# A change to a kernel

A Trainium2 kernel in Tile. Each change is traced through the code before it is run; then its result is given, and at the end why.

## The inputs

From the reference program:

~~~python
D_MODEL = 1024
BATCH = 1
SEQ = 1024
DEPTH = 1
DEC_BATCH = 1
DEC_SEQ = 32
PAST_LEN = 128
CHUNK = 64
N_PAST_CHUNKS = 8
ATT_HEADS = 8
ATT_HEAD_DIM = 64
ATT_WIDTH = ATT_HEADS * ATT_HEAD_DIM
MAX_REL = 256
REL_SIZE = MAX_REL + CHUNK
M_HEADS = 4
M_HEAD_DIM = 128
M_WIDTH = M_HEADS * M_HEAD_DIM
CONV_W = 4
D_FF = -(-8 * D_MODEL // (3 * 256)) * 256
IN_WIDTH = 3 * ATT_WIDTH + 4 * M_WIDTH + 2 * M_HEADS + 2 * D_MODEL
EPS = 1e-6
NEG = -1e30
kernel_name = 'hybrid_stream_bandattn_mlstm_step'
_drawn_inputs = setup_inputs
def setup_inputs(seed: int = 0) -> dict:
    key = jax.random.key(seed)
    ks = jax.random.split(key, 32)
    f32 = jnp.float32
    D = D_MODEL
    def nrm(k, shape, scale):
        return jax.random.normal(k, shape, f32) * scale
    pc = min(N_PAST_CHUNKS * CHUNK, PAST_LEN)
    b_if = jnp.concatenate([
        nrm(ks[14], (DEPTH, M_HEADS), 0.1),
        jnp.linspace(3.0, 6.0, M_HEADS, dtype=f32)[None, :] + nrm(ks[15], (DEPTH, M_HEADS), 0.1),
    ], axis=-1)
    return {
        'x_prompt': nrm(ks[0], (BATCH, SEQ, D), 1.0),
        'x_sample': nrm(ks[1], (DEC_BATCH, DEC_SEQ, D), 1.0),
        'cache_k': nrm(ks[2], (DEPTH, DEC_BATCH, pc, ATT_HEADS, ATT_HEAD_DIM), 1.0),
        'cache_v': nrm(ks[3], (DEPTH, DEC_BATCH, pc, ATT_HEADS, ATT_HEAD_DIM), 1.0),
        'state_conv': nrm(ks[4], (DEPTH, DEC_BATCH, CONV_W - 1, 2 * M_WIDTH), 1.0),
        'state_C': nrm(ks[5], (DEPTH, DEC_BATCH, M_HEADS, M_HEAD_DIM, M_HEAD_DIM), 1.0),
        'state_n': nrm(ks[6], (DEPTH, DEC_BATCH, M_HEADS, M_HEAD_DIM), 1.0),
        'state_m': nrm(ks[7], (DEPTH, DEC_BATCH, M_HEADS), 1.0),
        'c_prompt': nrm(ks[8], (BATCH, D), 1.0),
        'c_sample': nrm(ks[9], (DEC_BATCH, D), 1.0),
        'w_ada': nrm(ks[10], (DEPTH, D, 6 * D), 0.5 * D ** -0.5),
        'b_ada': nrm(ks[11], (DEPTH, 6 * D), 0.02),
        'g_mix': 1.0 + nrm(ks[12], (DEPTH, D), 0.02),
        'w_in': nrm(ks[13], (DEPTH, D, IN_WIDTH), D ** -0.5),
        'b_if': b_if,
        'conv_w': nrm(ks[16], (DEPTH, CONV_W, 2 * M_WIDTH), CONV_W ** -0.5),
        'conv_b': nrm(ks[17], (DEPTH, 2 * M_WIDTH), 0.02),
        'rel_bias': nrm(ks[18], (DEPTH, ATT_HEADS, REL_SIZE), 0.5),
        'mh_gain': 1.0 + nrm(ks[19], (DEPTH, M_WIDTH), 0.02),
        'w_br_att': nrm(ks[20], (DEPTH, ATT_WIDTH, D), ATT_WIDTH ** -0.5),
        'w_br_mlstm': nrm(ks[21], (DEPTH, M_WIDTH, D), M_WIDTH ** -0.5),
        'w_out': nrm(ks[22], (DEPTH, D, D), D ** -0.5),
        'g_ffn': 1.0 + nrm(ks[23], (DEPTH, D), 0.02),
        'w_gate_up': nrm(ks[24], (DEPTH, D, 2 * D_FF), D ** -0.5),
        'w_down': nrm(ks[25], (DEPTH, D_FF, D), D_FF ** -0.5),
        'g_final': 1.0 + nrm(ks[26], (D,), 0.02),
    }
def setup_inputs(seed=0):
    import zlib
    import numpy as np
    out = dict(_drawn_inputs(seed))
    spreads = {}
    factors = {'cache_k': 3.1, 'rel_bias': 4.908, 'mh_gain': 28.668, 'g_ffn': 8.0, 'g_final': 7.47}
    for name, (base, spread) in spreads.items():
        noise = np.random.default_rng([zlib.crc32(name.encode()), seed]).standard_normal(out[name].shape)
        drawn = base * np.exp(spread * noise) if base else spread * noise
        out[name] = jnp.asarray(drawn.astype(out[name].dtype))
    for name, factor in factors.items():
        out[name] = (out[name] * factor).astype(out[name].dtype)
    return out
~~~

## The kernel

This version passes the check below. Parts that the changes do not touch are left out, as marked.

~~~python
from contextlib import ExitStack
import concourse.bass as bass
import concourse.tile as tile
from concourse import mybir
from concourse.masks import make_identity
from concourse._compat import with_exitstack
F32 = mybir.dt.float32
F32R = mybir.dt.float32r
BF16 = mybir.dt.bfloat16
AF = mybir.ActivationFunctionType
ALU = mybir.AluOpType
ENG = mybir.EngineType
PSUM = bass.MemoryType.PSUM
DRAM = bass.MemoryType.DRAM
P = 128
D = 1024
S = 1024
TS = 32
T = S + TS
NT = 352
TILES = [(0, NT), (NT, 2 * NT), (2 * NT, 3 * NT)]
KD = D // P
H = 8
DH = 64
MH = 4
DFF = 2816
NF = DFF // P
EPS = 1e-6
# ... lines 29 to 34 stand in the diff
R_ADA, R_GMIX, R_GFFN, R_GAIN, R_CW, R_CB, R_C = 0, 48, 56, 64, 68, 100, 108
PASSES = ((0, 0), (1, 0), (0, 1))
def col_segments(lo, hi):
    out = []
    if lo < S:
        out.append((0, lo, min(hi, S)))
    if hi > S:
        out.append((1, max(lo, S), hi))
    return out
class Weights:
    def __init__(self):
        self.blocks = []
        self.loaded = self.split_n = self.done = 0
        self.ahead = 2
    def add(self, block):
        self.blocks.append(block)
    def advance(self):
        blocks = self.blocks
        n = len(blocks)
# ... lines 54 to 60 stand in the diff
            elif self.loaded < min(n, self.split_n + 3):
                x = blocks[self.loaded]
                x[3] = x[0]()
                self.loaded += 1
            else:
                return
    def use(self, w):
        self.advance()
        assert any(w is x for x in self.blocks[self.done:self.split_n])
        return w[3]
    def used(self, w):
        w[2] -= 1
class Side:
    def __init__(self):
        self.jobs = []
        self.later = []
    def start(self, gen, steps, ticks, delay=0):
        job = [gen, steps / ticks, -delay * steps / ticks]
        self.jobs.append(job)
        return job
    def step(self, job):
        try:
            next(job[0])
            return True
        except StopIteration:
            self.jobs.remove(job)
            return False
    def tick(self):
        for job in list(self.jobs):
            job[2] += job[1]
            while job[2] >= 1.0 and job in self.jobs:
                job[2] -= 1.0
                self.step(job)
    def drain(self, job):
        while job in self.jobs:
            self.step(job)
    def flush(self, n=1 << 30):
        while self.later and n:
            self.later.pop(0)()
            n -= 1
@with_exitstack
def hybrid_stream_step(
    ctx: ExitStack,
# ... lines 104 to 106 left out
    mh_gain, w_br_att, w_br_mlstm, w_out, g_ffn, w_gate_up, w_down, g_final,
# ... lines 108 to 110 left out
):
    nc = tc.nc
    dbg = dbg or {}
    pe, act, dve, pool, sp = nc.tensor, nc.scalar, nc.vector, nc.gpsimd, nc.sync
    xp, xs_in = x_prompt[0], x_sample[0]
    w_in, w_ada, w_out, w_down = w_in[0], w_ada[0], w_out[0], w_down[0]
    w_bra, w_brm, w_gu = w_br_att[0], w_br_mlstm[0], w_gate_up[0]
    cp = ctx.enter_context(tc.tile_pool(name="const", bufs=1))
    slots = ctx.enter_context(tc.tile_pool(name="slots", bufs=16))
    wraw = ctx.enter_context(tc.tile_pool(name="wraw", bufs=3))
# ... lines 121 to 128 stand in the diff
    def nm(s):
        uid[0] += 1
        return f"{s}_{uid[0]}"
    def slot(shape, dt=F32):
        return slots.tile(shape, dt, tag="s", name=nm("s"))
    def tmpt(shape=(P, T), dt=F32):
        return tmp.tile(list(shape), dt, tag="t", name=nm("t"))
    def mmt():
        return mm.tile([P, 512], F32, tag="mm", name=nm("mm"))
    def ps_s():
        return ps.tile([P, 1024], F32, tag="S", name=nm("psS"))
    def ps_t():
        return ps.tile([P, 1024], F32, tag="PT", name=nm("psT"))
    def ps_v():
        return ps.tile([P, 512], F32, tag="pv", name=nm("psV"))
    def f(ap):
        return ap.bitcast(F32)
    side = Side()
    W = Weights()
# ... lines 148 to 153 left out
    prow = tmpt((P, P))
# ... lines 155 to 164 left out
    for i in range(KD):
        if i % 2 == 0:
            xt = slot([P, 2, D])
# ... lines 168 to 171 left out
    xsm = slot([TS, D])
# ... lines 173 to 179 left out
    def param_cols():
        pt = ps_v()
        pe.transpose(pt[:, :NR], prow[:NR], ident[:NR, :NR])
        dve.tensor_copy(cols, pt[:, :NR])
        act.activation(csil, cols[:, R_C:R_C + 16].rearrange("p (c k) -> p c k", c=2), AF.Silu)
# ... lines 185 to 190 left out
    def bcast_cols(dst, col, widths, base):
        at, i = base, 0
# ... lines 193 to 217 left out
    def square_sum(i):
        n = P if i < 8 else TS
        src = xtok[i] if i < 8 else xsm
# ... lines 221 to 223 left out
        pt = mmt()
# ... lines 225 to 236 left out
        pt = mmt()
# ... lines 238 to 254 left out
    def first_ada():
        for k in range(KD):
# ... lines 257 to 271 left out
            elif k > 1:
                for j in ((0,), (1,), (), (), (2, 3), (4,))[k - 2]:
                    normalised(j)
                if k == 5:
                    W.advance()
    sh1 = cp.tile([P, 2, KD], F32, name="sh1")
    s1 = cp.tile([P, 2, KD], F32, name="s1")
    def first_mod():
        arow = slot([4, 2048])
        act.activation(arow[:, :1024], psA[0][:4], AF.Copy)
        dve.tensor_copy(arow[:, 1024:], psA[1][:4])
        pt = ps_v()
# ... lines 284 to 286 left out
        for i, x in enumerate((sh1, s1)):
            bs = slice(8 * i, 8 * i + 8)
            dve.tensor_tensor(x, p3[:, 0:2, bs], bc2(cols[:, R_ADA + 8 * i:R_ADA + 8 * i + 8]), op=ALU.add)
            dve.tensor_tensor(x, p3[:, 2:4, bs], x, op=ALU.add)
        dve.tensor_scalar(s1, s1, 1.0, None, op0=ALU.add)
        dve.tensor_tensor(s1, s1, bc2(cols[:, R_GMIX:R_GMIX + 8]), op=ALU.mult)
    hs = []
    def first_h(j):
        h = slot([P, 2, T], F32R)
        hp = tmpt()
        for c, a, b in col_segments(0, T):
            act.activation(h[:, 0, a:b], xns[j][:, a:b], AF.Identity, bias=sh1[:, c, j:j + 1],
                           scale=s1[:, c, j:j + 1])
            pool.tensor_scalar(hp[:, a:b], xns[j][:, a:b], s1[:, c, j:j + 1], sh1[:, c, j:j + 1],
                               op0=ALU.mult, op1=ALU.add)
        dve.tensor_tensor(h[:, 1], hp, f(h[:, 0]), op=ALU.subtract)
        hs.append(h)
    def wsplit_tile():
        return wsp.tile([P, 2, 4, P], F32R, tag="wsp", name=nm("wsp"))
    def split_to(dst, src):
        act.activation(dst[:, 0], src, AF.Copy)
        dve.tensor_tensor(dst[:, 1], src, f(dst[:, 0]), op=ALU.subtract)
    def weight(parts, nk, uses=3, home=None):
        def load():
            raw = wraw.tile([P, KD, P], F32, tag="wraw", name=nm("wraw"))
            k = 0
            for src in parts:
                n = src.shape[0] // P
                sp.dma_start(raw[:, k:k + n], src.rearrange("(k p) c -> p k c", p=P))
                k += n
            return raw
        def split(raw):
            if home is slots:
                t = slot([P, 2, KD, P], F32R)
                wt = [t[:, :, :4], t[:, :, 4:]]
            else:
                wt = [wsplit_tile() for _ in range(0, nk, 4)]
            for i, t in enumerate(wt):
# ... lines 325 to 331 stand in the diff
        n = len(xt)
        for k in range(n):
            for q, (a, b) in enumerate(PASSES):
                pe.matmul(pt[:, :hi - lo], wt[(w0 + k) // 4][:, a, (w0 + k) % 4], xt[k][:, b, lo:hi],
                          start=(k == 0 and q == 0), stop=(k == n - 1 and q == 2))
            if k % 2 == 0 and k:
                side.flush(1)
            if k % 2 == 1:
                side.tick()
        if last:
            W.used(w)
        return pt[:, :hi - lo]
    def first_units(w):
        wt = W.use(w)
        pts = [mmt() for _ in TILES]
        for k in range(KD):
# ... lines 348 to 350 left out
            for pt, (lo, hi) in zip(pts, TILES):
                for q, (a, b) in enumerate(PASSES):
                    pe.matmul(pt[:, :hi - lo], wt[k // 4][:, a, k % 4], hs[k][:, b, lo:hi],
                              start=(k == 0 and q == 0), stop=(k == KD - 1 and q == 2))
        for _ in TILES:
            W.used(w)
        return [pt[:, :hi - lo] for pt, (lo, hi) in zip(pts, TILES)]
    gp_cm = tc.tile_pool(name="gates", bufs=1)
    gp = gp_cm.__enter__()
    att_cm = tc.tile_pool(name="att", bufs=2)
    ap_ = att_cm.__enter__()
    ya_d = dr.tile([4, P, T], F32, name="ya_d")
    rb_d = dr.tile([H, P, FLEN], F32, name="rb_d")
    g_d = dr.tile([16, P, T], F32, name="g_d")
    m_d = dr.tile([NC, P], F32, name="m_d")
    def w_cols(c0):
        return weight([w_in[:, c0:c0 + P]], KD)
    plan = []
    att_q, att_k, att_v, vst_t, kf_t, vf_t = {}, {}, {}, {}, {}, {}
    def k_block(hp):
        w = w_cols(KA + hp * P)
        def run():
            kt = att_k[hp] = slot([P, 2, T], F32R)
            kf = ap_.tile([P, T - 512], F32, tag="kf", name=nm("kf"), bufs=1)
            first = first_units(w) if hp == 0 else None
            for t, (lo, hi) in enumerate(TILES):
                pt = first[t] if hp == 0 else unit(w, 0, hs, lo, hi)
                split_to(kt[:, :, lo:hi], pt)
                a = max(lo, 512)
                if a < hi:
                    act.activation(kf[:, a - 512:hi - 512], pt[:, a - lo:], AF.Copy)
            W.advance()
            side.later += [lambda: None, lambda: k_tail(hp, kf), lambda: sample_tail(kf[:, 512:], new_k_s, hp)]
# ... lines 384 to 386 left out
        pt = mmt()
# ... lines 388 to 391 left out
        pt = mmt()
# ... lines 393 to 412 left out
    def split_heads(dst, src, eng=None):
        hi, lo = (dst[:, :, :, 0], dst[:, :, :, 1]) if len(dst.shape) == 5 else (dst[:, :, 0], dst[:, :, 1])
# ... lines 415 to 418 left out
        dve.tensor_tensor(lo, src, f(hi), op=ALU.subtract)
    def v_tail(hp, vf, g):
        if g == 0:
            att_v[hp] = slot([P, KD, 2, 2, DH], F32R)
        pt = mmt()
        for i in range(4):
            c0 = (g * 4 + i) * P
# ... lines 426 to 448 left out
    def gate_block(g, j):
        w = w_cols((GA, GM)[g] + j * P)
        def run():
            raw = tmpt()
# ... lines 453 to 469 left out
        pt = mmt()
# ... lines 471 to 484 left out
    def attention(hp):
# ... lines 486 to 490 left out
        def scores(it):
# ... lines 492 to 499 left out
            if qi < 8:
                n, q0 = P, qi * P
                k0 = max(0, q0 - 512)
                w = q0 + P - k0
                parts = [(0, 0, w)] if w <= 512 else [(0, 0, w // 2), (512, w // 2, w)]
# ... lines 505 to 589 left out
    GT9 = gp.tile([P, NB, 8], F32, name="gates9")
# ... lines 591 to 604 left out
    def mlstm_setup():
# ... lines 606 to 613 left out
        scr = tmpt((24, P))
        sp.dma_start(scr, state_conv[0, 0].rearrange("j (r c) -> (j r) c", c=P))
        pt = mmt()
# ... lines 617 to 619 left out
    def vm_block(pr):
        wd = 256 + (8 if pr == 0 else 0)
        def load():
            raw = slot([P, KD, 264])
            sp.dma_start(raw[:, :, :256],
                         w_in[:, VM + pr * 256:VM + (pr + 1) * 256].rearrange("(k p) c -> p k c", p=P))
            if pr == 0:
                sp.dma_start(raw[:, :, 256:264], w_in[:, GT:GT + 8].rearrange("(k p) c -> p k c", p=P))
            return raw
        def split(raw):
            wh, wl = slot([P, KD, 264], F32R), slot([P, KD, 264], F32R)
# ... lines 631 to 637 stand in the diff
            for i in range(NB):
                whl = W.use(w)
                n = P if i < 8 else TS
                pt = mmt()
                for k in range(KD):
                    for q, (a, b) in enumerate(PASSES):
                        pe.matmul(pt[:n, :wd], hs[k][:, a, i * P:i * P + n], whl[b][:, k, :wd],
                                  start=(k == 0 and q == 0), stop=(k == KD - 1 and q == 2))
                    if k % 2 == 0 and k:
                        side.flush(1)
                    if k % 2 == 1:
                        side.tick()
                W.used(w)
                dst = vp[:, i, :, :P] if i < 8 else vms[:, pr, :, :P]
                act.activation(dst, pt[:n, :256].rearrange("p (h c) -> p h c", h=2), AF.Copy)
                if pr == 0:
                    dve.tensor_tensor(GT9[:n, i], pt[:n, 256:264], bif[:n], op=ALU.add)
            W.advance()
            if pr == 0:
                gate_jobs.append(side.start(gate_math(), 1, 1))
# ... lines 658 to 660 left out
    def gcol(i):
        return gw[:, i].rearrange("p (b h) -> p b h", b=NB)
    def gate_math():
        fx = GT9[:, :, 4:8]
        lf, z, z2, acc, bcs, cs = (gcol(i) for i in range(6))
        dve.scalar_tensor_tensor(z, fx, -1.0, fx, op0=ALU.mult, op1=ALU.max)
# ... lines 667 to 670 left out
        dve.tensor_scalar(z2, z, 2.0, None, op0=ALU.add)
        dve.reciprocal(z2, z2)
        dve.tensor_tensor(z, z, z2, op=ALU.mult)
        yield
        dve.tensor_tensor(z2, z, z, op=ALU.mult)
        dve.tensor_scalar(acc, z2, 1.0 / 17.0, 1.0 / 15.0, op0=ALU.mult, op1=ALU.add)
        for c in (13, 11, 9, 7, 5, 3, 1):
            dve.tensor_tensor(acc, acc, z2, op=ALU.mult)
            dve.tensor_scalar(acc, acc, 1.0 / c, None, op0=ALU.add)
            if c % 4 == 1:
                yield
        dve.tensor_tensor(acc, acc, z, op=ALU.mult)
        dve.tensor_scalar(acc, acc, 2.0, None, op0=ALU.mult)
        dve.scalar_tensor_tensor(lf, fx, 0.0, acc, op0=ALU.min, op1=ALU.subtract)
# ... lines 685 to 691 left out
        pt = mmt()
# ... lines 693 to 703 left out
        pt = mmt()
# ... lines 705 to 715 left out
        pt = mmt()
# ... lines 717 to 735 left out
        pt = mmt()
# ... lines 737 to 754 left out
        pt = mmt()
# ... lines 756 to 795 left out
    def mlstm(pr):
        mp = mp_t[0]
        h0 = 2 * pr
        for job in conv_jobs + gate_jobs:
            side.drain(job)
# ... lines 801 to 809 left out
        def first(i):
# ... lines 811 to 814 left out
            src = m_d[r0:r0 + 2]
# ... lines 816 to 821 left out
            Wt = mp.tile([P, 2, P], F32, tag="W", name=nm("W"), bufs=3)
# ... lines 823 to 836 left out
        def second(i, Wt, kw, n, t0):
# ... lines 838 to 871 left out
            sq = mp.tile([P, P], F32, tag="sq", name=nm("sq"))
# ... lines 873 to 890 left out
        for i in range(NB + 3):
# ... lines 892 to 900 left out
            if i < NB:
                weigh(a[i][0], a[i][1], a[i][3])
            if 0 <= i - 1 < NB:
                _, Wt, kw, n, t0 = a.pop(i - 1)
# ... lines 905 to 907 left out
    ML_STEPS = 2 * (NB + 3)
    amod2 = cp.tile([P, 4, 2, KD], F32, name="amod2")
    gt1, sh2, s2, gt2 = (amod2[:, i] for i in range(4))
    def ada_rest():
        for ch in range(8):
            ac = tmpt((P, 2, 512))
            for k in range(KD):
                wa = gp.tile([P, 512], F32, tag="wa", name=nm("wa"), bufs=2)
                sp.dma_start(wa, w_ada[k * P:(k + 1) * P, 2 * D + ch * 512:2 * D + (ch + 1) * 512])
                for c in range(2):
                    if k == 0:
                        dve.tensor_scalar(ac[:, c], wa, csil[:, c, 0:1], None, op0=ALU.mult)
                    else:
                        dve.scalar_tensor_tensor(ac[:, c], wa, csil[:, c, k:k + 1], ac[:, c],
                                                 op0=ALU.mult, op1=ALU.add)
                    yield
            pt = mmt()
# ... lines 925 to 929 left out
            dve.tensor_tensor(amod2[:, ch // 2, :, (ch % 2) * 4:(ch % 2 + 1) * 4],
                              pt[:, :8].rearrange("p (c k) -> p c k", c=2),
                              cols[:, r0:r0 + 4].unsqueeze(1).to_broadcast([P, 2, 4]), op=ALU.add)
            yield
        dve.tensor_scalar(s2, s2, 1.0, None, op0=ALU.add)
        dve.tensor_tensor(s2, s2, bc2(cols[:, R_GFFN:R_GFFN + KD]), op=ALU.mult)
# ... lines 936 to 938 left out
    def om_block(b):
        w = w_cols(OM + b * P)
        def run():
            if b % 2 == 0:
                om[b // 2] = slot([P, 2, T])
            for lo, hi in TILES:
                pt = unit(w, 0, hs, lo, hi)
                act.activation(om[b // 2][:, b % 2, lo:hi], pt, AF.Copy)
        run.w = w
        return run
    def branch_operands():
        for b in range(4):
            o = om[b // 2][:, b % 2]
            act.activation(o, o, AF.Sigmoid)
# ... lines 953 to 959 stand in the diff
            for h in range(MH):
                sp.dma_start(dbg["ym"][h], om[h // 2][:, h % 2])
        for b in range(4):
# ... lines 963 to 969 stand in the diff
    def chain(*gens):
        for g in gens:
            yield from g
    def b_qkv(hp):
        return [k_block(hp), v_block(hp), q_block(hp)]
    gates = [(g, j) for j in range(KD) for g in range(2)]
    def b_gates(a, b):
        return [gate_block(g, j) for g, j in gates[a:b]]
    def mix(a, b):
        out = []
        for i, x in enumerate(a):
            out.append(x)
            out += b[i * len(b) // len(a):(i + 1) * len(b) // len(a)]
        return out
    def open_mls():
        att_cm.__exit__(None, None, None)
        mls_cm = tc.tile_pool(name="mls", bufs=2)
        mp_t.append(mls_cm.__enter__())
        mp_t.append(mls_cm)
    def conv_rows():
        yield
        pt = mmt()
        pe.transpose(pt[:48, :P], ncv, ident)
        ncr = tmpt((48, P))
# ... lines 994 to 997 left out
    segs = [
# ... lines 999 to 1003 left out
         lambda: attention(3), ATT_STEPS),
        (open_mls, [vm_block(1), conv_block(2), conv_block(6), conv_block(3), conv_block(7)],
         lambda: mlstm(0), ML_STEPS),
        (nothing, [om_block(b) for b in range(4)] + b_gates(6, 16),
         lambda: chain(mlstm(1), conv_rows(), branch_operands()), ML_STEPS + BR_STEPS + 3),
    ]
# ... lines 1010 to 1038 stand in the diff
        sp.dma_start(xres[j], xTs[j])
    for i, (before, blocks, gen, steps) in enumerate(segs):
        before()
        job = None
        if i == 1:
            ada = side.start(ada_rest(), ADA_STEPS, 400)
        if gen is not None:
            ticks = sum(4 * run.w[2] for run in blocks)
            delay = 13 if i >= 5 else 0
            job = side.start(gen(), steps, ticks - delay - 4, delay)
        for run in blocks:
            run()
        if job:
            side.drain(job)
    side.drain(ada)
    side.flush()
    mp_t[1].__exit__(None, None, None)
    gp_cm.__exit__(None, None, None)
    x2p = ctx.enter_context(tc.tile_pool(name="x2p", bufs=1))
    x2 = [x2p.tile([P, T], F32, name=f"x2_{j}") for j in range(KD)]
    merged = []
    for j in range(KD):
        ga, gm = tmpt(), tmpt()
        sp.dma_start(ga, g_d[2 * j])
        sp.dma_start(gm, g_d[2 * j + 1])
        sp.dma_start(x2[j], xres[j])
        mg = slot([P, 2, T], F32R)
        for lo, hi in TILES:
            act.activation(gm[:, lo:hi], gm[:, lo:hi], AF.Sigmoid)
            act.activation(ga[:, lo:hi], ga[:, lo:hi], AF.Sigmoid)
            pm = unit(w_merge[j], 4, ym, lo, hi, False)
            dve.tensor_tensor(gm[:, lo:hi], pm, gm[:, lo:hi], op=ALU.mult)
            pa = unit(w_merge[j], 0, ya, lo, hi)
            dve.tensor_tensor(ga[:, lo:hi], pa, ga[:, lo:hi], op=ALU.mult)
            dve.tensor_tensor(ga[:, lo:hi], ga[:, lo:hi], gm[:, lo:hi], op=ALU.add)
            split_to(mg[:, :, lo:hi], ga[:, lo:hi])
        merged.append(mg)
# ... lines 1076 to 1081 stand in the diff
        pt = ps_v()
        rs = x2p.tile([P, 2, 8], F32, tag="rs", name=nm("rs"), bufs=2)
        dve.memset(rs[:, 0], 1.0)
        for i, (a, b) in enumerate(subs):
            lo = a - a % NT
            sq = sq_last[lo]
            pe.matmul(pt[:b - a, i:i + 1], ss[:, a:b], ones[:, 0:1], start=True, stop=False)
            pe.matmul(pt[:b - a, i:i + 1], sq[:, a - lo:b - lo], ones[:, 0:1], start=False, stop=True)
        for n in sorted({b - a for a, b in subs}):
            for i, (a, b) in enumerate(subs):
                if b - a == n:
                    dve.tensor_scalar(rs[:n, 0, i:i + 1], pt[:n, i:i + 1], 1.0 / D, EPS, op0=ALU.mult, op1=ALU.add)
        pool.tensor_tensor(rs[:, 1], rs[:, 0], mhalf[:, :8], op=ALU.pow)
        yield
        bcast_cols(rb2, rs[:, 1], [b - a for a, b in subs], a0)
        yield
        todo = []
        for lo, hi in tiles:
# ... lines 1100 to 1106 stand in the diff
                                             op0=ALU.mult, op1=ALU.mult)
                    act.activation(h2[j][:, 0, a:b], hv, AF.Identity, bias=sh2[:, c, j:j + 1])
                if todo:
                    low(*todo.pop())
                todo.append((hp, j, lo, hi))
                yield
        low(*todo.pop())
    def low(hp, j, lo, hi):
        for c, a, b in col_segments(lo, hi):
            dve.scalar_tensor_tensor(h2[j][:, 1, a:b], hp[:, a - lo:b - lo], sh2[:, c, j:j + 1],
                                     f(h2[j][:, 0, a:b]), op0=ALU.add, op1=ALU.subtract)
    for pi, tiles in enumerate(parts):
        if pi == 1:
            job = side.start(second_norm(parts[0]), 11, 40)
        for j in range(KD):
            for lo, hi in tiles:
                pt = unit(w_o[pi][j], 0, merged, lo, hi)
                for c, a, b in col_segments(lo, hi):
                    dve.scalar_tensor_tensor(x2[j][:, a:b], pt[:, a - lo:b - lo], gt1[:, c, j:j + 1], x2[j][:, a:b],
                                             op0=ALU.mult, op1=ALU.add)
# ... lines 1127 to 1133 stand in the diff
                    else:
                        sq_last[lo] = sq
        if pi == 1:
            side.drain(job)
# ... lines 1138 to 1145 stand in the diff
            self.st = x2p.tile([P, 4], F32, tag="fst", name=nm("fst"), bufs=4)
            self.y = tmpt((P, D))
            self.parts = 0
        def take(self, j0, j1):
            n = self.b - self.a
            w = self.py[0].shape[1] // P
            for j in range(j0, j1):
                o = (j % w) * P
                pe.transpose(self.py[j // w][:n, o:o + P], x2[j][:, self.a:self.b], ident)
            for c, py in enumerate(self.py):
                lo, hi = max(j0, c * w), min(j1, (c + 1) * w)
                if lo < hi:
                    act.activation(self.y[:n, lo * P:hi * P], py[:n, (lo - c * w) * P:(hi - c * w) * P], AF.Square,
                                   accum_out=self.st[:n, self.parts:self.parts + 1])
                    self.parts += 1
        def scale(self):
            n, st = self.b - self.a, self.st
            for i in range(1, self.parts):
                pool.tensor_tensor(st[:n, 0:1], st[:n, 0:1], st[:n, i:i + 1], op=ALU.add)
            pool.tensor_scalar(st[:n, 0:1], st[:n, 0:1], 1.0 / D, EPS, op0=ALU.mult, op1=ALU.add)
            pool.tensor_tensor(st[:n, 3:4], st[:n, 0:1], mhalf[:n, 0:1], op=ALU.pow)
        def put(self, cuts=1):
            n, y = self.b - self.a, self.y
            out = y_prompt[0, self.a:self.b] if self.a < S else y_sample[0]
            w = self.py[0].shape[1] // (cuts // len(self.py))
            for c in range(cuts):
                cs = slice(c * w, (c + 1) * w)
                py = self.py[c * len(self.py) // cuts]
                o = c * w % py.shape[1]
# ... lines 1175 to 1184 stand in the diff
                last.put()
# ... lines 1186 to 1237 stand in the diff
    for x in ends:
        x.put(2)
_INS = ["x_prompt", "x_sample", "cache_k", "cache_v", "state_conv", "state_C", "state_n", "state_m",
        "c_prompt", "c_sample", "w_ada", "b_ada", "g_mix", "w_in", "b_if", "conv_w", "conv_b", "rel_bias",
        "mh_gain", "w_br_att", "w_br_mlstm", "w_out", "g_ffn", "w_gate_up", "w_down", "g_final"]
_KV = (1, 1, 512, H, DH)
_OUTS = [(1, S, D), (1, TS, D), _KV, _KV, (1, 1, 3, D), (1, 1, MH, P, P), (1, 1, MH, P), (1, 1, MH),
         (1, 1, TS, H, DH), (1, 1, TS, H, DH), (1, 1, 3, D), (1, 1, MH, P, P), (1, 1, MH, P), (1, 1, MH)]
def kernel(**inputs):
# ... lines 1247 to 1253 left out
    for name in _INS:
# ... lines 1255 to 1259 left out
        args.append(nc.dram_tensor(f"in_{name}_dram", a.shape, _mybir.dt.from_np(a.dtype), kind="ExternalInput").ap())
    for i, shape in enumerate(_OUTS):
        args.append(nc.dram_tensor(f"out_{i}_dram", shape, F32, kind="ExternalOutput").ap())
# ... lines 1263 to 1266 left out
~~~

## The check

Each version is built for the chip and then run in the instruction-level simulator with its race detector on. The run must end, and the outputs must be finite and agree with the reference within bounds. A version can fail by a data race, a semaphore race, a deadlock, NaN or inf, wrong values, a read of memory that it has not written, or a refusal by the build. The simulator fills memory that was never written with NaN and refuses most reads of bytes that still belong to an earlier tile. Tile gives a tile its slot at its first write; tiles of one tag take their slots in the order in which the code first writes them, while other ready work may be reordered; a deadlock over slots is found when the kernel is built.

## Change 1, to the kernel above

~~~diff
--- before.py
+++ after.py
@@ -29,6 +29,7 @@
 BIG = 1e30
 WIN = 640
 FLEN = 767
+HALF, QUART = T // 2, T // 4
 NB = 9
 NC = NB * MH
 QA, KA, VA, QM, KM, VM, OM, GT, GA, GM = 0, 512, 1024, 1536, 2048, 2560, 3072, 3584, 3592, 4616
@@ -54,7 +55,8 @@
         while self.done < n and blocks[self.done][2] == 0:
             self.done += 1
         while True:
-            if self.split_n < min(n, self.done + self.ahead) and self.split_n < self.loaded:
+            room = self.split_n < min(n, self.done + self.ahead, self.loaded)
+            if room and sum(x[4] for x in blocks[self.done:self.split_n + 1]) <= 4:
                 x = blocks[self.split_n]
                 x[3] = x[1](x[3])
                 self.split_n += 1
@@ -121,8 +123,10 @@
     wsp = ctx.enter_context(tc.tile_pool(name="wsp", bufs=4))
     tmp = ctx.enter_context(tc.tile_pool(name="tmp", bufs=4))
     dr = ctx.enter_context(tc.tile_pool(name="scratch", bufs=1, space=DRAM))
-    mm = ctx.enter_context(tc.tile_pool(name="mm", bufs=3, space=PSUM))
-    ps = ctx.enter_context(tc.tile_pool(name="ps", bufs=1, space=PSUM))
+    mm_cm = tc.tile_pool(name="mm", bufs=3, space=PSUM)
+    mm = mm_cm.__enter__()
+    ps_cm = tc.tile_pool(name="ps", bufs=1, space=PSUM)
+    ps = ps_cm.__enter__()
     if "auto" not in dbg:
         ctx.enter_context(tc.manual_schedule(engines={ENG.PE, ENG.Activation, ENG.DVE, ENG.Pool}))
     uid = [0]
@@ -325,7 +329,7 @@
                 n = min(4, nk - 4 * i)
                 split_to(t[:, :, :n], raw[:, 4 * i:4 * i + n])
             return wt
-        return [load, split, uses, None]
+        return [load, split, uses, None, 0 if home is slots else -(-nk // 4)]
     def unit(w, w0, xt, lo, hi, last=True):
         wt = W.use(w)
         pt = mmt()
@@ -631,7 +635,7 @@
             act.activation(wh[:, :, :wd], raw[:, :, :wd], AF.Copy)
             dve.tensor_tensor(wl[:, :, :wd], raw[:, :, :wd], f(wh[:, :, :wd]), op=ALU.subtract)
             return wh, wl
-        w = [load, split, NB, None]
+        w = [load, split, NB, None, 0]
         def run():
             vp = vm[pr] = slot([P, 8, 2, P + 1])
             pool.memset(vp[:, :, :, P:P + 1], 1.0)
@@ -953,7 +957,7 @@
             dve.tensor_tensor(o, o, hm_n[b // 2][:, b % 2], op=ALU.mult)
             y = slot([P, 2, T], F32R)
             yield
-            split_to(y[:, :, 0:T], o)
+            split_to(y, o)
             ym.append(y)
             yield
         if "ym" in dbg:
@@ -963,7 +967,7 @@
             raw = tmpt()
             sp.dma_start(raw, ya_d[b])
             y = slot([P, 2, T], F32R)
-            split_to(y[:, :, 0:T], raw)
+            split_to(y, raw)
             ya.append(y)
             yield
     BR_STEPS = 12
@@ -1010,29 +1014,63 @@
     for _, blocks, _, _ in segs:
         for run in blocks:
             W.add(run.w)
+    class Seven:
+        def __init__(self, fb):
+            self.fb = fb
+            self.s = {}
+            raw = {}
+            def load():
+                for c in range(2):
+                    raw[c] = wraw.tile([P, KD, P], F32, tag="wraw", name=nm("wraw"))
+                    c0 = c * DFF + fb * P
+                    sp.dma_start(raw[c], w_gu[:, c0:c0 + P].rearrange("(k p) c -> p k c", p=P))
+            def a(i, j):
+                return raw[i][:, 4 * j:4 * j + 4]
+            def sums(*names):
+                if "s3" in names:
+                    self.tiles = tmpt((P, 2, 4, P)), tmpt((P, 2, 4, P))
+                    for i, n in enumerate(("s3", "s2", "s1", "s4")):
+                        self.s[n] = self.tiles[i // 2][:, i % 2]
+                x = self.s
+                for n in names:
+                    u, v, op = {"s1": lambda: (a(1, 0), a(1, 1), ALU.add),
+                                "s2": lambda: (x["s1"], a(0, 0), ALU.subtract),
+                                "s3": lambda: (a(0, 0), a(1, 0), ALU.subtract),
+                                "s4": lambda: (a(0, 1), x["s2"], ALU.subtract)}[n]()
+                    pool.tensor_tensor(x[n], u, v, op=op)
+            def block(src, names=(), ld=lambda: None):
+                def split(_):
+                    sums(*names)
+                    t = wsplit_tile()
+                    split_to(t, src())
+                    return [t]
+                return [ld, split, 1, None, 1]
+            self.blocks = [
+                block(lambda: a(0, 0), ("s3",), load),
+                block(lambda: self.s["s3"], ("s1", "s2")),
+                block(lambda: a(0, 1)),
+                block(lambda: self.s["s2"], ("s4",)),
+                block(lambda: self.s["s1"]),
+                block(lambda: a(1, 1)),
+                block(lambda: self.s["s4"]),
+            ]
     w_merge = [weight([w_bra[:, j * P:(j + 1) * P], w_brm[:, j * P:(j + 1) * P]], KD) for j in range(KD)]
     parts = [TILES[:1], TILES[1:]]
-    parts_d = [[(0, 396), (396, 792)], [(792, T)]]
     w_o = [[weight([w_out[:, j * P:(j + 1) * P]], KD, len(p)) for j in range(KD)] for p in parts]
-    groups = [range(0, 6), range(6, 12), range(12, 17), range(17, 22)]
-    w_f, w_d = {}, {}
-    for gi, grp in enumerate(groups):
-        for fb in grp:
-            pool_ = slots if fb == 1 else wsp
-            w_f[fb] = (weight([w_gu[:, fb * P:(fb + 1) * P]], KD, 3, pool_),
-                       weight([w_gu[:, DFF + fb * P:DFF + (fb + 1) * P]], KD, 3, pool_))
-        for pi, p in enumerate(parts_d if gi == len(groups) - 1 else [TILES]):
-            for j in range(KD):
-                w_d[gi, pi, j] = weight([w_down[grp[0] * P:(grp[-1] + 1) * P, j * P:(j + 1) * P]], len(grp), len(p))
-    for w in w_merge + w_o[0] + w_o[1]:
+    NPLAIN = 3
+    w_f = [[weight([w_gu[:, c * DFF + fb * P:c * DFF + (fb + 1) * P]], KD, 3, slots if fb == 1 else None)
+            for c in range(2)] for fb in range(NPLAIN)]
+    seven = [Seven(fb) for fb in range(NPLAIN, NF)]
+    parts_d = [(0, HALF), (HALF, HALF + QUART), (HALF + QUART, T)]
+    chunks = [(k, min(k + KD, NF)) for k in range(0, NF, KD)]
+    w_d = [[[weight([w_down[a * P:b * P, j * P:(j + 1) * P]], b - a, 1) for a, b in chunks]
+            for j in range(KD)] for _ in parts_d]
+    for w in w_merge + w_o[0] + w_o[1] + [w for ws in w_f for w in ws] + [w for x in seven for w in x.blocks]:
         W.add(w)
-    for gi, grp in enumerate(groups):
-        for fb in grp:
-            W.add(w_f[fb][0])
-            W.add(w_f[fb][1])
-        for pi in range(2 if gi == len(groups) - 1 else 1):
-            for j in range(KD):
-                W.add(w_d[gi, pi, j])
+    for ws in w_d:
+        for wj in ws:
+            for w in wj:
+                W.add(w)
     first_ada()
     first_mod()
     for j in range(KD):
@@ -1076,6 +1114,8 @@
     ss, rb2 = tmpt(), tmpt()
     sq_last = {}
     h2 = []
+    def half_tile():
+        return x2p.tile([P, HALF], F32, tag="sl", name=nm("sl"), bufs=5)
     def second_norm(tiles):
         a0, a1 = tiles[0][0], tiles[-1][1]
         subs = [(a, min(a + P, hi)) for lo, hi in tiles for a in range(lo, hi, P)]
@@ -1100,7 +1140,7 @@
             for j in range(KD):
                 if len(h2) <= j:
                     h2.append(slot([P, 2, T], F32R))
-                hp = x2p.tile([P, NT], F32, tag="sl", name=nm("hp"), bufs=5)
+                hp = half_tile()
                 for c, a, b in col_segments(lo, hi):
                     hv = hp[:, a - lo:b - lo]
                     dve.scalar_tensor_tensor(hv, x2[j][:, a:b], s2[:, c, j:j + 1], rb2[:, a:b],
@@ -1127,7 +1167,7 @@
                 if j == 0:
                     act.activation(ss[:, lo:hi], x2[j][:, lo:hi], AF.Square)
                 else:
-                    sq = x2p.tile([P, NT], F32, tag="sl", name=nm("sq2"), bufs=5)
+                    sq = half_tile()[:, :NT]
                     act.activation(sq, x2[j][:, lo:hi], AF.Square)
                     if j < KD - 1:
                         pool.tensor_tensor(ss[:, lo:hi], ss[:, lo:hi], sq, op=ALU.add)
@@ -1138,8 +1178,116 @@
     if "x2" in dbg:
         for j in range(KD):
             sp.dma_start(dbg["x2"][j], x2[j])
+    a_d = dr.tile([NF, P, T], F32, name="a_d")
+    TA, TB = [], []
+    def token_sums():
+        for k in range(4):
+            ha, hb = tmpt(), tmpt()
+            for x, j in ((ha, k), (hb, k + 4)):
+                pool.tensor_tensor(x, f(h2[j][:, 0]), f(h2[j][:, 1]), op=ALU.add)
+            yield
+            a1, a2, b1, b2 = ha[:, :HALF], ha[:, HALF:], hb[:, :HALF], hb[:, HALF:]
+            dve.tensor_tensor(a1, a2, a1, op=ALU.subtract)
+            dve.tensor_tensor(a2, b2, a2, op=ALU.subtract)
+            dve.tensor_tensor(b2, b2, a1, op=ALU.subtract)
+            dve.tensor_tensor(b1, b1, b2, op=ALU.subtract)
+            yield
+            for x, lst in ((ha, TA), (hb, TB)):
+                t = slot([P, 2, T], F32R)
+                split_to(t, x)
+                lst.append(t)
+                yield
+    def gate_unit(fb, t):
+        lo, hi = t
+        pg = unit(w_f[fb][0], 0, h2, lo, hi)
+        sl = half_tile()[:, :NT]
+        act.activation(sl, pg, AF.Silu)
+        return sl
+    def up_unit(fb, t, sl, at):
+        lo, hi = t
+        pu = unit(w_f[fb][1], 0, h2, lo, hi)
+        dve.tensor_tensor(at[:, lo:hi], pu, sl, op=ALU.mult)
+    job = side.start(second_norm(parts[1]), 19, 30)
+    W.ahead = 4
+    acts = [tmpt(), tmpt()]
+    for t in TILES:
+        if t is TILES[2]:
+            side.drain(job)
+            job = side.start(token_sums(), 4, 16)
+        for fb in range(2):
+            up_unit(fb, t, gate_unit(fb, t), acts[fb])
+    for fb in range(2):
+        sp.dma_start(a_d[fb], acts[fb])
+    job[1] = 12 / 20
+    for fb in range(2, NPLAIN):
+        at = tmpt()
+        gates_ = [gate_unit(fb, t) for t in TILES]
+        for t, x in zip(TILES, gates_):
+            up_unit(fb, t, x, at)
+        sp.dma_start(a_d[fb], at)
+    side.drain(job)
+    side.flush()
+    ps_cm.__exit__(None, None, None)
+    mm_cm.__exit__(None, None, None)
+    pd = ctx.enter_context(tc.tile_pool(name="psd", bufs=1, space=PSUM))
+    def wide(i):
+        return pd.tile([P, 1024], F32, tag=f"w{i}", name=nm("psw"))
+    def quarters(t):
+        return t.rearrange("p (i c) -> p i c", i=2)[:, :, :QUART]
+    def halved(ap):
+        return ap.rearrange("p (i c) -> p i c", i=2)
+    def product(w, x):
+        wt, = W.use(w)
+        acc = quarters(wide(turn[0] % 4))
+        turn[0] += 1
+        for i in range(2):
+            c = slice(i * QUART, (i + 1) * QUART)
+            for k in range(4):
+                for q, (a, b) in enumerate(PASSES):
+                    pe.matmul(acc[:, i], wt[:, a, k], x[k][:, b, c], start=(k == 0 and q == 0),
+                              stop=(k == 3 and q == 2))
+        W.used(w)
+        return acc
+    turn = [0]
+    B11, B21 = ([h2[k + o][:, :, :HALF] for k in range(4)] for o in (0, 4))
+    B22 = [h2[k + 4][:, :, HALF:] for k in range(4)]
+    T1, T3, T4, T2 = ([t[k][:, :, c] for k in range(4)]
+                      for t in (TA, TB) for c in (slice(0, HALF), slice(HALF, T)))
+    def seven_products(x):
+        p1, g1, u3 = half_tile(), half_tile(), half_tile()
+        at = tmpt()
+        a1, a2 = at[:, :HALF], at[:, HALF:]
+        p1h, g1h, u3h, a1h, a2h = (halved(t) for t in (p1, g1, u3, a1, a2))
+        b = x.blocks
+        m = product(b[0], B11)
+        act.activation(p1h, m, AF.Copy)
+        m7 = product(b[1], T3)
+        m = product(b[2], B21)
+        dve.tensor_tensor(g1h, m, p1h, op=ALU.add)
+        act.activation(g1, g1, AF.Silu)
+        m = product(b[3], T2)
+        dve.tensor_tensor(p1h, m, p1h, op=ALU.add)
+        dve.tensor_tensor(u3h, m7, p1h, op=ALU.add)
+        m = product(b[4], T1)
+        dve.tensor_tensor(a2h, m, u3h, op=ALU.add)
+        dve.tensor_tensor(p1h, m, p1h, op=ALU.add)
+        m = product(b[5], T4)
+        dve.tensor_tensor(a1h, m, u3h, op=ALU.add)
+        dve.tensor_tensor(a1, a1, g1, op=ALU.mult)
+        m = product(b[6], B22)
+        dve.tensor_tensor(p1h, m, p1h, op=ALU.add)
+        act.activation(p1, p1, AF.Silu)
+        dve.tensor_tensor(a2, a2, p1, op=ALU.mult)
+        sp.dma_start(a_d[x.fb], at)
+    for x in seven:
+        seven_products(x)
     gB = tmpt((P, D))
     sp.dma_start(gB, bass.AP(g_final.tensor, g_final.offset, [[0, P], [1, D]]))
+    act_t = []
+    def act_load(k, a, b, o):
+        raw = half_tile()
+        sp.dma_start(raw[:, :b - a], a_d[k][:, a:b])
+        split_to(act_t[k][:, :, o:o + b - a], raw[:, :b - a])
     class Finish:
         def __init__(self, a, b, py):
             self.a, self.b, self.py = a, b, py
@@ -1175,10 +1323,10 @@
                 dve.scalar_tensor_tensor(y[:n, cs], py[:n, o:o + w], self.st[:n, 3:4], gB[:n, cs],
                                          op0=ALU.mult, op1=ALU.mult)
                 sp.dma_start(out[:, cs], y[:n, cs])
-    def finish_some(n):
+    def finish_some(i0, i1):
         last = None
-        for i in range(n):
-            x = Finish(i * P, (i + 1) * P, [ps_s() if i % 2 == 0 else ps_t()])
+        for i in range(i0, i1):
+            x = Finish(i * P, (i + 1) * P, [wide(2 + i % 2)])
             x.take(0, KD)
             x.scale()
             if last:
@@ -1186,52 +1334,55 @@
             last = x
             yield
         last.put()
-    def gate_unit(fb, t):
-        lo, hi = t
-        pg = unit(w_f[fb][0], 0, h2, lo, hi)
-        sl = x2p.tile([P, NT], F32, tag="sl", name=nm("sl"), bufs=5)
-        act.activation(sl, pg, AF.Silu)
-        return sl
-    def up_unit(fb, t, sl, at):
-        lo, hi = t
-        pu = unit(w_f[fb][1], 0, h2, lo, hi)
-        dve.tensor_tensor(sl, pu, sl, op=ALU.mult)
-        split_to(at[:, :, lo:hi], sl)
-    for gi, grp in enumerate(groups):
-        acts = []
-        if gi == 0:
-            job = side.start(second_norm(parts[1]), 19, 30)
-            W.ahead = 4
-            acts = [slot([P, 2, T], F32R) for _ in range(2)]
-            for t in TILES:
-                if t is TILES[2]:
-                    W.ahead = 3
-                for fb in range(2):
-                    up_unit(fb, t, gate_unit(fb, t), acts[fb])
-                if t is TILES[1]:
-                    side.drain(job)
-            W.ahead = 2
-        for fb in grp[len(acts):]:
-            at = slot([P, 2, T], F32R)
-            sl = [gate_unit(fb, t) for t in TILES]
-            for t, x in zip(TILES, sl):
-                up_unit(fb, t, x, at)
-            acts.append(at)
-        last = gi == len(groups) - 1
-        for pi, part in enumerate(parts_d if last else [TILES]):
-            if pi == 1:
-                job = side.start(finish_some(6), 7, 12)
-            for j in range(KD):
-                if pi == 1 and j == KD - 1:
-                    side.drain(job)
-                    ends = [Finish(6 * P, 7 * P, [ps_s()]), Finish(7 * P, S, [ps_t()]), Finish(S, T, [ps_v(), mmt()])]
-                    for x in ends:
-                        x.take(0, j)
-                for lo, hi in part:
-                    pt = unit(w_d[gi, pi, j], 0, acts, lo, hi)
-                    for c, a, b in col_segments(lo, hi):
-                        dve.scalar_tensor_tensor(x2[j][:, a:b], pt[:, a - lo:b - lo], gt2[:, c, j:j + 1],
-                                                 x2[j][:, a:b], op0=ALU.mult, op1=ALU.add)
+    def later_acts():
+        for k in range(NF):
+            act_load(k, *parts_d[2], QUART)
+            yield
+    for k in range(0, NF, 2):
+        t = slot([P, 2, 2, HALF], F32R)
+        act_t += [t[:, 0], t[:, 1]]
+    for k in range(4):
+        act_load(k, 0, HALF, 0)
+    n = 0
+    for pi, (a, b) in enumerate(parts_d):
+        ni = (b - a) // QUART
+        o = QUART if pi == 2 else 0
+        for j in range(KD):
+            if pi == 2 and j == KD - 1:
+                side.drain(job)
+                ends = [Finish(6 * P, 7 * P, [wide(2)]), Finish(7 * P, S, [wide(3)]), Finish(S, T, [wide((n + 1) % 2)])]
+                for x in ends:
+                    x.take(0, j)
+            acc = quarters(wide(n % 2))
+            n += 1
+            for ci, (k0, k1) in enumerate(chunks):
+                wt = W.use(w_d[pi][j][ci])
+                for i in range(ni):
+                    c = slice(o + i * QUART, o + (i + 1) * QUART)
+                    for k in range(k0, k1):
+                        if pi == 0 and j == 0 and i == 0 and k + 4 < NF:
+                            act_load(k + 4, 0, HALF, 0)
+                        for q, (x, y) in enumerate(PASSES):
+                            pe.matmul(acc[:, i], wt[(k - k0) // 4][:, x, (k - k0) % 4], act_t[k][:, y, c],
+                                      start=(k == 0 and q == 0), stop=(k == NF - 1 and q == 2))
+                        if k % 2 == 1:
+                            side.tick()
+                W.used(w_d[pi][j][ci])
+                if pi == 0 and j == KD - 1:
+                    for k in range(k0, k1):
+                        act_load(k, *parts_d[1], 0)
+            for c, u, v in col_segments(a, b):
+                if ni == 2:
+                    dve.scalar_tensor_tensor(halved(x2[j][:, a:b]), acc, gt2[:, 0, j:j + 1], halved(x2[j][:, a:b]),
+                                             op0=ALU.mult, op1=ALU.add)
+                else:
+                    dve.scalar_tensor_tensor(x2[j][:, u:v], acc[:, 0, u - a:v - a], gt2[:, c, j:j + 1], x2[j][:, u:v],
+                                             op0=ALU.mult, op1=ALU.add)
+        if pi == 0:
+            job = side.start(chain(later_acts(), finish_some(0, 4)), NF + 5, 75)
+        elif pi == 1:
+            side.drain(job)
+            job = side.start(finish_some(4, 6), 3, 40)
     for x in ends:
         x.take(KD - 1, KD)
         x.scale()
~~~

### Trace

1. The hunks, in diff order.
- Constants `HALF, QUART = 528, 264`.
- `advance` limits splits by the sum of `x[4]` (wsp tiles) <= 4 as well as by `ahead`.
- PSUM pools `mm` and `ps` become closable. `weight` and `vm_block` gain a fifth field.
- `split_to(y, o)` and `split_to(y, raw)` take whole tiles.
- `Seven`: two `wraw` tiles, two `tmp` tiles and seven one-tile wsp blocks for each fb from 3 to 21.
- The block lists become 3 plain fbs, 19 Sevens and `w_d` in three column parts.
- `half_tile` is [P, 528] with tag "sl" and bufs=5.
- `a_d` is in DRAM. `token_sums` uses tmp tiles and 8 slots. The activations now live in tmp.
- PSUM pool `psd` has four tags of two banks each. `product` and `seven_products` are new.
- `finish_some` and the down projection are rewritten over `act_t`.

2. Algebra. Does the seven-product scheme give the right sums? With A = [[gate lo, gate hi], [up lo, up hi]], the weights are s1 = A21+A22, s2 = s1-A11, s3 = A11-A21, s4 = A12-s2. In `token_sums`, a1 = B12-B11 = T1, a2 = B22-B12 = T3, b2 = B22-T1 = T2, b1 = B21-T2 = -T4. The generator yields TA first half, TA second, TB first, TB second, matching `T1, T3, T4, T2`. C11 = P1+P2 is g1 and C22 = P1+P6+P7+P5 is a2. C21 = u3 + A22(-T4) is a1, so the plus sign is correct. C12 = P1+P6+P5+P3 is p1. Closed by `dve.tensor_tensor(a1h, m, u3h, op=ALU.add)`.

3. PSUM. The old pools take 3 + 2 + 2 + 1 = 8 banks. The new pool takes 4 x 2 = 8 after both have closed. `quarters` puts i=0 and i=1 in separate banks at 264 fp32 each, so each `start` clears only its own bank, in line with the zero region in the Trainium skill's PSUM page. `m7` sits in the tag of product 1. That tag returns at product 5, after `dve.tensor_tensor(u3h, m7, p1h, ...)`. Each vector instruction has at most one PSUM input. This closes.

4. wsp and wraw. Number the blocks from `w_f[0][0]`: fb0 = 0,1; fb1 = 2,3 (slots, weight 0); fb2 = 4,5; seven[0] = 6..12. Blocks 0 to 3 sum to 2+2+0+0 = 4 and are all split at the first use. Blocks 4, 5 and 6 are then loaded, which is four raw tiles on three buffers. Does that lock? The fourth is a DMA issued on SP, an engine outside the `manual_schedule` set. It waits only for the split of block 4, which reads an older raw tile. No lock there. Between Sevens, the next load comes with five blocks split. Raw[0] is then free and only raw[1] is held, so 1 + 2 = 3 fits.

5. The slots pool, 16 buffers. h2 takes 8, fb1's weights 2 and TA/TB 8. At the end of TILES[2] the count is 8+2+2 = 12. The fb1 weights then end, so 8+8 = 16 fits. `act_t` is first written after the last Seven's products.

6. The tmp pool has `bufs=4`, and every `tmpt` uses tag "t". Are there ever five tiles live? In TILES[0] and TILES[1], `rb2` and two `acts` make 3. At TILES[2] the users of `ss` and `rb2` have ended. Then `acts` plus ha0 and hb0 make 4. It is exactly full and still legal.

7. Emission of `token_sums`. Each k has four steps: Pool sums that first write ha and hb, the DVE differences, the TA split, the TB split. The rate is 4/16 = 0.25. TILES[2] runs four units, each ticking at k = 1, 3, 5, 7, so 16 ticks and exactly 4 steps. k=0 is complete and the residue is 0. `job[1] = 12 / 20` then makes the rate 0.6.

8. fb2 gates. Three units give 12 ticks and 7.2, so seven steps: all four of k=1 and the first three of k=2. ha2 is finished and hb2 still awaits its TB split. The `acts` are drained by their DMAs to `a_d`, which wait on nothing here.

9. The first `up_unit` of fb2 starts with `W.use`, which calls `advance`. The three gate units have taken block 4's count from 3 to 0, so `done` = 5. Block 6 sums to 2+1 = 3 and is split: `sums("s3")` creates `self.tiles` and Pool writes s3 in the first tile. Block 7 sums to 2+1+1 = 4 and is split too: `sums("s1", "s2")` writes s1 in the second tile. Block 8 would make 5 and stops. Both sum tiles are now live. The first is read until block 9 (s2) is split, the second until block 12 (s4). Live tmp: two sum tiles and hb2, 3 in all.

10. Ticks inside that same unit. Tick 13 gives 7.8. Tick 14 gives 8.4: step 8, the TB2 split, after which hb2 can be released. Tick 15 gives 9.0 and tick 16 gives 9.6. Rounding may put step 9 at tick 15 or 16, yet both lie inside this unit. Step 9 is k=3: `ha, hb = tmpt(), tmpt()` and the Pool adds that first write ha3 and hb3. Live tmp: two sum tiles, ha3 and hb3 = 4.

11. After the unit returns, `up_unit` emits `dve.tensor_tensor(at[:, lo:hi], pu, sl, op=ALU.mult)`, the first write of fb2's `at`. That is a fifth tile on four buffers. Who can free one?
- ha3 and hb3 need the DVE differences of step 10 and the splits of steps 11 and 12. All are emitted after this multiply, and DVE is in the `manual_schedule` set, so it keeps code order.
- The sum tiles need the splits of blocks 9 and 12. Those contain DVE subtracts emitted later still.

Could `at` take its slot before ha3 and hb3? Tiles of one tag are first written in code order, and both Pool adds come earlier in the code. The DVE stream therefore waits on a release that only its own later instructions can produce. The cycle is certain.

12. Does an earlier release break it? `acts`, `ss`, `rb2`, ha2 and hb2 are already counted as gone. No left-out line runs between the points counted, since the loop, `unit`, `tick`, `advance` and `token_sums` are all printed. The suspicion stands.

13. Remaining places. Down projection: `act_load(k + 4, ...)` runs four blocks ahead of its reader. Part 1 loads columns 0:264 after the j=7 matmuls that read them, and part 2 uses offset `QUART`, disjoint from part 1. `wide(2)` and `wide(3)` serve the Finish objects, while `wide(n % 2)` serves the accumulators. Nothing there is met sooner.

14. Weighing. The arithmetic, PSUM, wsp, wraw and slots counts close. The tmp pool does not: at fb2's first up multiply it needs s-tile 1, s-tile 2, ha3, hb3 and `at` on four buffers, and every release sits behind the blocked DVE instruction. The forecast is a slot deadlock, found when the kernel is built.

Verdict before the run: it deadlocks (chance of passing: 4 in 100).

### Result

The version deadlocked.

~~~text
DeadlockException: Deadlock detected!
Tile wraw_1466_10653 (needed by I-10654, InstDMACopy from kernel.py::1026) is waiting for a slot of tag 'wraw' of pool 'wraw' (bufs=3); all of that tag's slots are held by wraw_1383_9922, wraw_1384_9924, wraw_1465_10651.
Tile t_1431_10392 (needed by I-10542, InstTensorTensor from kernel.py::1209) is waiting for a slot of tag 't' of pool 'tmp' (bufs=4); all of that tag's slots are held by t_1445_10499, t_1446_10500, t_1451_10538, t_1452_10539.
If the tiles on a line above must be live at the same time, raise bufs= for their tag or give some of them another tag.
  line 1414, in kernel: with _tile.TileContext(nc) as tc:
~~~

## Trying a fix

Steps 9 to 11 found it. On the `tmp` line, `t_1431_10392` fits fb2's `at`; the holders `t_1445`, `t_1446` fit the sum tiles, `t_1451`, `t_1452` ha3 and hb3. Loads `wraw_1465`, `wraw_1466` wait behind it. `token_sums` must finish before `up_unit`.

~~~diff
--- before.py
+++ after.py
@@ -1223,4 +1223,5 @@
         at = tmpt()
         gates_ = [gate_unit(fb, t) for t in TILES]
+        side.drain(job)
         for t, x in zip(TILES, gates_):
             up_unit(fb, t, x, at)
~~~

After the drain, ha3 and hb3 have all their readers in code before `advance` creates the sum tiles, so two sum tiles and `at` need three of four buffers. The drain itself peaks at four, ha2 to hb3. Slots reach 8 + 8 = 16 once fb1's weights are read. Each later Seven holds at most two sum tiles, its `at` and one draining `at`. The untested down projection and the numerical bounds remain the main risk. Chance of passing: 68 in 100.

The patched version passed the check.

The pass confirms that emitting the rest of `token_sums` before the first `up_unit` removes the cycle; the patched version was not run on a chip. The patch cures the fault. It gives up spreading the last five steps over the up units, and the later `side.drain(job)` is now redundant. "Loads `wraw_1465`, `wraw_1466` wait" is false for the first, which holds a slot. "must finish" is too strong: delaying `seven[0]`'s first split would also serve.

## Why change 1 failed

The deciding rule comes from the check's text: tiles of one tag are first written in code order. DVE is under `manual_schedule`, so it cannot pass a multiply that waits for a slot. Before the change, the activations sat in `slots`, and neither sum tiles nor `token_sums` drew on `tmp`, so these lines could not fill the four buffers.

On a chip. The build stops while the instructions are being ordered, so no program exists and nothing reaches a chip.

The trace in hindsight. The forecast was right, and steps 9 to 11 decided it. The recount agrees: 16 ticks at 0.25 give 4 steps, 12 at 0.6 give 7.2, and the ninth step falls by tick 16.

One side remark is false. Step 13 gives the Finish objects only `wide(2)` and `wide(3)`, but the third of `ends` takes `wide((n + 1) % 2)`, one of the two accumulator tags. It played no part in this failure, and the patched version passed with that line unchanged.

The message likely settles step 10's rounding doubt: its numbers leave hardly any room between the k=3 tiles and the blocked multiply, so step 9 came at tick 16. Step 4's "No lock there" stands too. With `raw[0]` of `seven[0]` freed by its fourth split, the load for `seven[1]` needs 1 + 2 = 3 buffers. The patched version left the loads alone and passed, so the wraw wait followed from the stopped DVE stream.

To carry over. When background generators and weight prefetch draw from one tag, count live tiles at each first write, including those taken inside `W.use` and `side.tick` of the same unit. Where the count exceeds `bufs`, check that enough of the releases do not depend on instructions emitted after that write on a manually ordered engine.
